# A change to a kernel

A Trainium2 kernel in Tile for eight cores. Each change is traced through the code before it is run; then its result is given, and at the end why.

## The inputs

From the reference program:

~~~python
D_MODEL = 2048
BATCH = 1
SEQ = 256
DEPTH = 1
HEAD_DIM = 128
NSA_HEADS = 8
NSA_KV_GROUPS = 2
NSA_HEADS_PER_GROUP = NSA_HEADS // NSA_KV_GROUPS
NSA_WIDTH = NSA_HEADS * HEAD_DIM
NSA_KV = NSA_KV_GROUPS * HEAD_DIM
NSA_BRANCHES = 3
CMP_BLOCK = 32
CMP_STRIDE = 16
CMP_HIDDEN = 512
SEL_BLOCK = 64
N_SELECT = 16
WINDOW = 512
DIFF_HEADS = 4
DIFF_QK_DIM = 128
DIFF_V_DIM = 2 * DIFF_QK_DIM
DIFF_WIDTH = DIFF_HEADS * DIFF_V_DIM
MIX_WIDTH = NSA_WIDTH + DIFF_WIDTH
IN_SIZES = (NSA_WIDTH,
            NSA_KV, NSA_KV,
            NSA_KV, NSA_KV,
            NSA_KV, NSA_KV,
            NSA_HEADS * NSA_BRANCHES,
            NSA_WIDTH,
            2 * DIFF_HEADS * DIFF_QK_DIM,
            2 * DIFF_HEADS * DIFF_QK_DIM,
            DIFF_WIDTH,
            DIFF_WIDTH)
IN_WIDTH = sum(IN_SIZES)
Q_BLOCK = 128
ROPE_THETA = 10000.0
NORM_EPS = 1e-6
SUBLN_EPS = 1e-5
NEG_INF = -1e30
FORCE_SCORE = 1e9
kernel_name = 'hymba_nsa_diffattn_hybrid'
def setup_float32(seed: int = 0) -> dict:
    key = jax.random.key(0)
    ks = jax.random.split(key, 16)
    f32 = jnp.float32
    nrm = lambda k, shape, s: jax.random.normal(k, shape, f32) * s
    return {
        'x': nrm(ks[0], (BATCH, SEQ, D_MODEL), 1.0),
        'norm_w': 1.0 + nrm(ks[1], (DEPTH, D_MODEL), 0.01),
        'w_in': nrm(ks[2], (DEPTH, D_MODEL, IN_WIDTH), D_MODEL ** -0.5),
        'cmp_pos': nrm(ks[3], (DEPTH, CMP_BLOCK, HEAD_DIM), 0.1),
        'cmp_k_w1': nrm(ks[4], (DEPTH, CMP_BLOCK * HEAD_DIM, CMP_HIDDEN), (CMP_BLOCK * HEAD_DIM) ** -0.5),
        'cmp_k_w2': nrm(ks[5], (DEPTH, CMP_HIDDEN, HEAD_DIM), CMP_HIDDEN ** -0.5),
        'cmp_v_w1': nrm(ks[6], (DEPTH, CMP_BLOCK * HEAD_DIM, CMP_HIDDEN), (CMP_BLOCK * HEAD_DIM) ** -0.5),
        'cmp_v_w2': nrm(ks[7], (DEPTH, CMP_HIDDEN, HEAD_DIM), CMP_HIDDEN ** -0.5),
        'lam_q1': nrm(ks[8], (DEPTH, DIFF_QK_DIM), 0.1),
        'lam_k1': nrm(ks[9], (DEPTH, DIFF_QK_DIM), 0.1),
        'lam_q2': nrm(ks[10], (DEPTH, DIFF_QK_DIM), 0.1),
        'lam_k2': nrm(ks[11], (DEPTH, DIFF_QK_DIM), 0.1),
        'subln_w': 1.0 + nrm(ks[12], (DEPTH, DIFF_V_DIM), 0.01),
        'w_out': nrm(ks[13], (DEPTH, MIX_WIDTH, D_MODEL), MIX_WIDTH ** -0.5),
        'final_norm_w': 1.0 + nrm(ks[14], (D_MODEL,), 0.01),
    }
def setup_float32(seed=0):
    import zlib
    import numpy as np
    out = dict(_drawn_inputs(seed))
    spreads = {}
    factors = {'norm_w': 8.0,
     'cmp_pos': 5.129,
     'lam_q1': 2.807,
     'lam_k1': 3.762,
     'lam_q2': 2.878,
     'subln_w': 8.0,
     'final_norm_w': 5.568}
    for name, (base, spread) in spreads.items():
        noise = np.random.default_rng([zlib.crc32(name.encode()), seed]).standard_normal(out[name].shape)
        drawn = base * np.exp(spread * noise) if base else spread * noise
        out[name] = __import__('jax').numpy.asarray(drawn.astype(out[name].dtype))
    for name, factor in factors.items():
        out[name] = (out[name] * factor).astype(out[name].dtype)
    return out
def setup_inputs():
    return {k: jnp.asarray(v).astype(jnp.bfloat16) for k, v in setup_float32(0).items()}
~~~

## The kernel

This version passes the check below.

~~~python
import ml_dtypes
import numpy as np
import concourse.bass as bass
from concourse import mybir
from concourse.masks import make_causal_mask, make_identity
from concourse.libnrt import PhysicalAddress, get_dma_mask_from_physical, logical_to_physical_core_id
from concourse.kernels.custom_comms.operand import DstId, remote_transfer
BF = mybir.dt.bfloat16
FH = mybir.dt.float16
F32 = mybir.dt.float32
ALU = mybir.AluOpType
ACT = mybir.ActivationFunctionType
AX = mybir.AxisListType
ALL = ("core_a", "core_b", "hbm")
SCALE = 128 ** -0.5
NEG = -1e30
K_C, Z_A, Q_B, V_B = 1024, 2584, 3608, 5656
def input_shard_spec():
    return {
        "w_out": (None, None, ALL),
        "cmp_k_w1": (None, ALL, None),
        "cmp_v_w1": (None, ALL, None),
        "cmp_k_w2": (None, ALL, None),
        "cmp_v_w2": (None, ALL, None),
        "cmp_pos": (None, ALL, None),
        "final_norm_w": (ALL,),
    }
def send_arms(tc, cc, sem, mk, local_sem, sent):
    start = list(sent)
    for arm in tc.SwitchCoreId([mybir.EngineType.Pool], n=256):
        me = arm.logical % 8
        base = arm.logical - me
        ps = arm.pa.phys
        todo = []
        for r, src, dst in mk(me):
            pd = logical_to_physical_core_id(base + r, arm.node_id_4 & 1, trn_type="TRN2")
            todo.append((pd, src, dst))
        if not todo:
            continue
        todo.sort(key=lambda z: bin(get_dma_mask_from_physical(ps, z[0])).count("1"))
        per, taken, transfers = 16 // len(todo), 0, []
        for pd, src, dst in todo:
            free = get_dma_mask_from_physical(ps, pd) & ~taken
            mine = [e for e in range(16) if free >> e & 1][:per]
            assert len(mine) == per
            mask = sum(1 << e for e in mine)
            taken |= mask
            pa = PhysicalAddress.from_phys(pd)
            transfers.append(
                remote_transfer(
                    dst_ids=[DstId(rid=pa.rid, pnc=pa.pnc)],
                    dma_engine_mask=mask,
                    remote_sem=sem.sem,
                    src=src,
                    dst=dst,
                )
            )
        cc.remote_dma_fused(transfers, local_sem=local_sem)
        sent[me] = start[me] + bin(taken).count("1")
def rope_table():
    pos = np.arange(256, dtype=np.float32)
    inv = (10000.0 ** (-np.arange(0, 128, 2, dtype=np.float32) / 128)).astype(np.float32)
    ang = pos[:, None] * inv[None, :]
    return by_partition(np.concatenate([np.cos(ang), np.sin(ang)], axis=1))
def by_partition(tab):
    return np.ascontiguousarray(tab.reshape(2, 128, -1).transpose(1, 0, 2)).astype(np.float16)
def kernel(tc, ins, outs):
    E = mybir.EngineType
    with (
        tc.sbuf_pool(name="big", bufs=1) as pool,
        tc.sbuf_pool(name="work", bufs=2) as work,
        tc.psum_pool(name="pp", bufs=4) as pp,
        tc.psum_pool(name="pm", bufs=4) as pm,
        tc.manual_schedule(engines={E.PE, E.Activation, E.DVE, E.Pool, E.SP}),
    ):
        hybrid(tc, ins, outs, pool, work, pp, pm)
def hybrid(tc, ins, outs, pool, work, pp, pm):
    nc = tc.nc
    v, s, pe, sy, gp = nc.vector, nc.scalar, nc.tensor, nc.sync, nc.gpsimd
    out = outs[0]
    groups = [list(range(8))]
    d_rope = nc.inline_tensor(rope_table(), name="rope")
    factors = np.zeros((8, 12), np.float32)
    for r in range(8):
        lo, hi = r % 2, r % 4 // 2
        rot_d, rot_a, rot_b = 1 - lo, SCALE * (1 - hi), SCALE if hi == 0 else 1.0
        factors[r, :9] = rot_d, -rot_d, lo, rot_a, -rot_a, hi, rot_b, -rot_b, NEG * (1 - lo)
    d_fac = nc.inline_tensor(factors, name="factors")
    def T(name, shape, dt):
        return pool.tile(shape, dt, name=name)
    X = T("X", [128, 2, 2048], BF)
    xr = ins["x"][0].rearrange("(a p) c -> p a c", p=128)
    NWr = T("NWr", [16, 128], BF)
    s.dma_start(out=NWr[:], in_=ins["norm_w"][0].rearrange("(k p) -> k p", p=128))
    def load_x(j):
        sy.dma_start(out=X[:, :, j * 512:(j + 1) * 512], in_=xr[:, :, j * 512:(j + 1) * 512])
    for j in range(3):
        load_x(j)
    IDB = T("IDB", [128, 128], BF)
    make_identity(nc, IDB[:])
    IDB = IDB[:]
    SMr = T("SMr", [8, 128], BF)
    gp.dma_start(out=SMr[0:4, :], in_=ins["cmp_pos"][0])
    for k, nm in enumerate(("lam_q1", "lam_q2", "lam_k1", "lam_k2")):
        gp.dma_start(out=SMr[4 + k:5 + k, :], in_=ins[nm][0:1, :])
    CAUS = T("CAUS", [128, 128], BF)
    make_causal_mask(nc, CAUS[:], NEG)
    CAUS = CAUS[:]
    CMSK = T("CMSK", [128, 2, 15], BF)
    gp.memset(CMSK[:], 0.0)
    for a in range(2):
        gp.affine_select(
            out=CMSK[:, a, :], in_=CMSK[:, a, :], compare_op=ALU.is_ge, fill=NEG,
            base=128 * a - 31, pattern=[[-16, 15]], channel_multiplier=1,
        )
    s.preload_act_table_set("natural_log_exp_and_others")
    WARM = T("WARM", [128, 512], BF)
    v.memset(WARM[:], 0.0)
    vpid = v.partition_id()
    gsel = v.snap(vpid // 4)
    xoff = v.snap(vpid * 256)
    def row_rsqrt(dst, ssq):
        s.activation(dst, ssq, ACT.Ln, scale=1.0 / 2048, bias=EPS[:])
        s.activation(dst, dst, ACT.Exp, scale=-0.5)
    EPS = T("EPS", [128, 1], F32)
    MHALF = T("MHALF", [128, 1], F32)
    v.memset(EPS[:], 1e-6)
    v.memset(MHALF[:], -0.5)
    sent = [0] * 8
    casts = []
    def keep_warm(n):
        w = pp.tile([128, 512], F32, name="warm", tag="proj")
        for _ in range(n):
            pe.matmul(w[:], WARM[:, 0:128], WARM[:], start=True, stop=True)
    W2K = T("W2K", [64, 128], BF)
    W2V = T("W2V", [64, 128], BF)
    SUBb = T("SUBb", [128, 256], BF)
    FNWb = T("FNWb", [128, 256], BF)
    pid = sy.partition_id()
    g4 = sy.snap(pid // 4)
    i4 = sy.snap(pid % 4)
    i_hi = sy.snap(i4 // 2)
    i_lo = sy.snap(i4 % 2)
    off_d = sy.snap(pid * 256 + K_C)
    w_in = ins["w_in"]
    def load_w(tile, off, parts, some=None):
        n = 16 // parts
        for h in some or range(parts):
            sy.dma_start(
                out=tile[:, h * n:(h + 1) * n, :],
                in_=w_in[0, h * n * 128:(h + 1) * n * 128, bass.ds(off, 256)].rearrange("(k p) c -> p k c", p=128),
            )
    WD = T("WD", [128, 16, 256], BF)
    WA = T("WA", [128, 16, 256], BF)
    WB = T("WB", [128, 16, 256], BF)
    hts = [pool.tile([128, 4, 256], FH, name=f"HT{j}", tag=f"ht{j}") for j in range(4)]
    WC = [pool.tile([128, 4, 256], BF, name=f"WC{j}", tag=f"wc{j}") for j in range(4)]
    TABD = T("TABD", [128, 2, 192], FH)
    TABA = T("TABA", [128, 2, 192], FH)
    TABB = T("TABB", [128, 2, 192], FH)
    ROPE = T("ROPE", [128, 2, 128], FH)
    FAC = T("FAC", [128, 12], F32)
    load_w(WD, off_d, 4, [0])
    load_x(3)
    load_w(WD, off_d, 4, [1, 2, 3])
    sy.dma_start(out=FAC[:], in_=d_fac[bass.ds(pid, 1), :].broadcast_to([128, 12]))
    sy.dma_start(out=ROPE[:], in_=d_rope[:, :, :])
    off_a = sy.snap(g4 * 512 + i_lo * 256 + i_hi * Z_A)
    load_w(WA, off_a, 4)
    off_b = sy.snap(g4 * 256 + i_lo * 512 + i_hi * 1024 + Q_B)
    off_c = sy.snap(g4 * 512 + i_lo * 256 + i_hi * 1024 + V_B)
    load_w(WB, off_b, 8, [0, 1, 2, 3])
    W1K = T("W1K", [128, 4, 512], BF)
    W1V = T("W1V", [128, 4, 512], BF)
    for W1, nm in ((W1K, "cmp_k_w1"), (W1V, "cmp_v_w1")):
        for r in range(4):
            sy.dma_start(out=W1[:, r, :], in_=ins[nm][0, r * 128:(r + 1) * 128, :])
    load_w(WB, off_b, 8, [4, 5, 6, 7])
    sy.dma_start(out=W2K[:], in_=ins["cmp_k_w2"][0])
    sy.dma_start(out=W2V[:], in_=ins["cmp_v_w2"][0])
    MSKD = T("MSKD", [128, 256], BF)
    for h in range(8):
        sy.dma_start(
            out=WC[h // 2][:, 2 * (h % 2):2 * (h % 2) + 2, :],
            in_=w_in[0, h * 256:(h + 1) * 256, bass.ds(off_c, 256)].rearrange("(k p) c -> p k c", p=128),
        )
    sy.dma_start(out=SUBb[:], in_=ins["subln_w"][0:1, :].broadcast_to([128, 256]))
    sy.dma_start(out=FNWb[:], in_=ins["final_norm_w"][:].rearrange("(o c) -> o c", o=1).broadcast_to([128, 256]))
    KC = T("KC", [128, 32, 4], FH)
    VCB = T("VCB", [128, 32, 4], FH)
    KS = T("KS", [128, 256], FH)
    KW = T("KW", [128, 256], FH)
    VS = T("VS", [128, 2, 128], FH)
    VW = T("VW", [128, 2, 128], FH)
    GR = T("GR", [128, 2, 3], FH)
    QA = T("QA", [128, 256], FH)
    ZA = T("ZA", [128, 256], FH)
    QB = T("QB", [128, 2, 128], FH)
    KB = T("KB", [128, 2, 256], FH)
    VB = T("VB", [128, 2, 256], FH)
    ZB = T("ZB", [128, 256], FH)
    HR = T("HR", [64, 8, 64], FH)
    CKR = T("CKR", [128, 8, 60], FH)
    MA = [T(f"MA{t}", [128, 8, 128], BF) for t in range(2)]
    MB = [T(f"MB{h}", [128, 8, 128], BF) for h in range(2)]
    YR = [T(f"YR{t}", [128, 8, 256], BF) for t in range(2)]
    QR = [T(f"QR{t}", [128, 9, 2], F32) for t in range(2)]
    shared = [KC[:, 0:30, :], VCB[:, 0:30, :], HR[:], CKR[:], MA[0][:], MA[1][:], MB[0][:], MB[1][:], YR[0][:], YR[1][:], QR[0][:, 0:8], QR[1][:, 0:8]]
    shared += [b[:] for b in (KS, KW, VS, VW, GR, QA, ZA, QB, KB, VB, ZB)]
    with tc.collective(replica_groups=groups, shared_outs=shared, sems=19) as cc:
        s_cmp, s_kv, s_a, s_b, s_c, s_h, s_ck = cc.sems[:7]
        s_ma, s_mb, s_y, s_q = cc.sems[7:9], cc.sems[9:11], cc.sems[11:15], cc.sems[15:17]
        l_send, l_cast = cc.sems[17:19]
        def broadcast(dst, src, sem, **how):
            n = cc.remote_dma_broadcast_einops(dst, src, remote_sem=sem, local_sem=l_cast, **how)
            cc.wait_inc(sem, n, acquire=[dst])
            casts.append(src)
        IDH = T("IDH", [128, 128], FH)
        NW = T("NW", [128, 16], F32)
        ONES = T("ONES", [128, 128], F32)
        v.memset(ONES[:], 1.0)
        v.memset(KC[:, 31, :], 0.0)
        for t in range(2):
            v.memset(QR[t][:, 8, :], 0.5e-6)
        v.memset(VCB[:, 30:32, :], 0.0)
        SSP = T("SSP", [128, 2, 4], F32)
        junk = T("junk", [128, 2048], BF)
        junk2 = T("junk2", [128, 2048], BF)
        def squares(c):
            lo, hi = 512 * c, 512 * c + 512
            s.activation(junk[:, lo:hi], X[:, 0, lo:hi], ACT.Square, accum_out=SSP[:, 0, c:c + 1])
            v.scalar_tensor_tensor(
                junk2[:, lo:hi], X[:, 1, lo:hi], 1.0, X[:, 1, lo:hi], ALU.mult, ALU.mult, accum_out=SSP[:, 1, c:c + 1]
            )
        keep_warm(5)
        squares(0)
        nwp = pm.tile([128, 16], BF, name="nwp", tag="m")
        pe.transpose(nwp[:], NWr[:], IDB[0:16, 0:16])
        v.tensor_copy(NW[:], nwp[:])
        def project(W, pss, q, parts=4, ts=(0, 1)):
            n = 16 // parts
            for t in ts:
                for k in range(n * q, n * q + n):
                    pe.matmul(
                        pss[t][:, 0:256], HT[k // 4][:, k % 4, t * 128:(t + 1) * 128], (W[:, k, :] if W is not WC else W[k // 4][:, k % 4, :]),
                        start=(k == 0), stop=(k == 15),
                    )
        def accs(name):
            return [pp.tile([128, 512], F32, name=name, tag="proj") for _ in range(2)]
        psd = accs("psd")
        HT = hts
        SSQ = T("SSQ", [128, 2], F32)
        RS = T("RS", [128, 2], F32)
        for j in range(4):
            for kk in range(2):
                ps = pm.tile([128, 2, 256], BF, name="xt", tag="m")
                for k2 in range(2):
                    k = 4 * j + 2 * kk + k2
                    for t in range(2):
                        pe.transpose(ps[:, k2, t * 128:(t + 1) * 128], X[:, t, k * 128:(k + 1) * 128], IDB)
                for k2 in range(2):
                    k = 4 * j + 2 * kk + k2
                    if kk == 0:
                        v.tensor_scalar_mul(HT[j][:, 2 * kk + k2, :], ps[:, k2, :], NW[:, k:k + 1])
                    else:
                        s.activation(HT[j][:, 2 * kk + k2, :], ps[:, k2, :], ACT.Copy, scale=NW[:, k:k + 1])
            if j >= 1:
                squares(j)
            if j >= 2:
                project(WD, psd, j - 2)
        v.reduce_sum(SSQ[:], SSP[:], axis=AX.X)
        row_rsqrt(RS[:], SSQ[:])
        def evac(pss, dst, t):
            s.activation(dst[:, :, t, :], pss[t][:, 0:256].rearrange("p (g d) -> p g d", g=2), ACT.Copy, scale=RS[:, t:t + 1])
        def table(TAB, k, add=None):
            if add is None:
                v.tensor_scalar_mul(TAB[:, :, 0:64], ROPE[:, :, 0:64], FAC[:, k:k + 1])
            else:
                v.tensor_scalar(TAB[:, :, 0:64], ROPE[:, :, 0:64], FAC[:, k:k + 1], FAC[:, add:add + 1], ALU.mult, ALU.add)
            v.tensor_scalar_mul(TAB[:, :, 64:128], ROPE[:, :, 64:128], FAC[:, k + 1:k + 2])
            v.tensor_scalar_mul(TAB[:, :, 128:192], ROPE[:, :, 64:128], FAC[:, k:k + 1])
        def rope_parts(xh, TAB, between=None):
            t1s = [work.tile([128, 2, 128], FH, name="t1", tag=f"t1_{t}") for t in range(2)]
            t2s = [work.tile([128, 2, 128], FH, name="t2", tag=f"t2_{t}") for t in range(2)]
            for t in range(2):
                x4 = xh[:, :, t, :].rearrange("p g (f d) -> p g f d", f=2)
                cosb = TAB[:, t, 0:64].unsqueeze(1).unsqueeze(1).broadcast_to([128, 2, 2, 64])
                v.tensor_mul(t1s[t][:].rearrange("p g (f d) -> p g f d", f=2), x4, cosb)
                t24 = t2s[t][:].rearrange("p g (f d) -> p g f d", f=2)
                for f in range(2):
                    sinb = TAB[:, t, 64 + 64 * f:128 + 64 * f].unsqueeze(1).broadcast_to([128, 2, 64])
                    v.tensor_mul(t24[:, :, f, :], x4[:, :, 1 - f, :], sinb)
                if t == 0 and between:
                    between()
            for t in range(2):
                v.tensor_add(t1s[t][:], t1s[t][:], t2s[t][:])
            return t1s
        def rope_t(parts):
            pts = []
            for h in range(2):
                pt = pm.tile([128, 256], FH, name="ropeT", tag="m")
                pts.append(pt)
                for t in range(2):
                    pe.transpose(pt[:, t * 128:(t + 1) * 128], parts[t][:, h, :], IDH[:])
            return pts
        project(WD, psd, 2)
        v.tensor_copy(IDH[:], IDB)
        XC = T("XC", [128, 2, 256], BF)
        v.tensor_copy(XC[:], X[:, :, bass.ds(xoff, 256)])
        project(WD, psd, 3)
        TD = T("TD", [128, 2, 256], FH)
        TDP = T("TDP", [128, 4, 16, 2, 4], FH)
        VD = T("VD", [128, 2, 2, 128], FH)
        GS = T("GS", [128, 8, 2, 3], FH)
        table(TABD, 0, 2)
        for t in range(2):
            evac(psd, VD, t)
        s.preload_act_table_set("exp_and_others")
        pd_ = rope_parts(VD, TABD)
        psa = accs("psa")
        project(WA, psa, 0)
        project(WA, psa, 1)
        smp = pm.tile([128, 8], BF, name="smp", tag="m")
        pe.transpose(smp[:], SMr[:], IDB[0:8, 0:8])
        SM = T("SM", [128, 8], F32)
        v.tensor_copy(SM[:], smp[:])
        gp.tensor_copy(KC[:, 30, :], SM[:, 0:4])
        gp.tensor_copy(VCB[:, 30, :], SM[:, 0:4])
        LAMP = T("LAMP", [128, 2], F32)
        gp.tensor_mul(LAMP[:], SM[:, 4:6], SM[:, 6:8])
        pt = rope_t(pd_)
        v.tensor_copy(TDP[:, :, :, 0, :], pt[0][:].rearrange("p (n q r) -> p q n r", q=4, r=4))
        s.copy(TDP[:, :, :, 1, :], pt[1][:].rearrange("p (n q r) -> p q n r", q=4, r=4))
        for g in range(2):
            s.copy(TD[:, g, :], pt[g][:])
        v.tensor_copy(GS[:], VD[:, 0, :, 0:24].rearrange("p t (h b) -> p h t b", b=3))
        table(TABA, 3, 5)
        table(TABB, 6)
        v.tensor_scalar_mul(MSKD[:, 0:128], CAUS, FAC[:, 0:1])
        v.tensor_scalar(MSKD[:, 128:256], CAUS, FAC[:, 2:3], FAC[:, 8:9], ALU.mult, ALU.add)
        def send_cmp(me):
            if me > 1:
                return []
            dst = KC if me == 0 else VCB
            return [
                (r, TDP[:, r % 4, r // 4:r // 4 + 15, :, :].rearrange("p n g r -> p (n g) r"), dst[:, 0:30, :])
                for r in range(8)
            ]
        def send_kv(me):
            if me in (2, 4):
                return [(r, TD[:, r // 4, :], (KS if me == 2 else KW)[:]) for r in range(8)]
            if me in (3, 5):
                return [(r, VD[:, r // 4, :, :], (VS if me == 3 else VW)[:]) for r in range(8)]
            if me == 6:
                return [(r, GS[:, r, :, :], GR[:]) for r in range(8)]
            return []
        send_arms(tc, cc, s_cmp, send_cmp, l_send, sent)
        cc.wait_inc(s_cmp, 4, acquire=[KC[:, 0:30, :], VCB[:, 0:30, :]])
        send_arms(tc, cc, s_kv, send_kv, l_send, sent)
        cc.wait_inc(s_kv, 10, acquire=[KS[:], KW[:], VS[:], VW[:], GR[:]])
        project(WA, psa, 2)
        project(WA, psa, 3)
        TA = T("TA", [128, 2, 256], FH)
        XA = T("XA", [128, 2, 2, 128], FH)
        for t in range(2):
            evac(psa, XA, t)
        pa_ = rope_parts(XA, TABA)
        psb = accs("psb")
        project(WB, psb, 0)
        project(WB, psb, 1)
        pt = rope_t(pa_)
        lps = pm.tile([128, 2], F32, name="lps", tag="m")
        pe.matmul(lps[:], ONES[:], LAMP[:], start=True, stop=True)
        s.copy(TA[:, 0, :], pt[0][:])
        v.tensor_copy(TA[:, 1, :], pt[1][:])
        LE = T("LE", [128, 2], F32)
        s.activation(LE[:], lps[:], ACT.Exp)
        NLAM = T("NLAM", [128, 1], F32)
        def send_a(me):
            g, i = me // 4, me % 4
            dst = QA if i < 2 else ZA
            return [(4 * g + 2 * (i % 2) + h, TA[:, h, :], dst[:]) for h in range(2)]
        send_arms(tc, cc, s_a, send_a, l_send, sent)
        cc.wait_inc(s_a, 16, acquire=[QA[:], ZA[:]])
        HS = T("HS", [64, 8, 64], FH)
        hpk = pm.tile([64, 512], F32, name="hpk", tag="m")
        hpv = pm.tile([64, 512], F32, name="hpv", tag="m")
        for r in range(4):
            pe.matmul(hpk[0:32, :], KC[:, :, r], W1K[:, r, :], start=(r == 0), stop=(r == 3))
        v.tensor_copy(HS[0:32].rearrange("p a b -> p (a b)"), hpk[0:32, :])
        for r in range(4):
            pe.matmul(hpv[32:64, :], VCB[:, :, r], W1V[:, r, :], start=(r == 0), stop=(r == 3))
        s.copy(HS[32:64].rearrange("p a b -> p (a b)"), hpv[32:64, :])
        broadcast(HR[:], HS[:], s_h, rearrange="R P S F -> S P R F")
        G = T("G", [128, 2, 3], F32)
        v.tensor_sub(NLAM[:], LE[:, 1:2], LE[:, 0:1])
        IDL = T("IDL", [128, 128], F32)
        v.tensor_scalar_add(NLAM[:], NLAM[:], -0.2)
        v.tensor_scalar_mul(IDL[:], IDH[:], NLAM[:])
        s.activation(G[:], GR[:], ACT.Tanh, scale=0.5)
        v.tensor_scalar(G[:], G[:], 0.25, 0.25, ALU.mult, ALU.add)
        def nsa_scores(K):
            sc = pm.tile([128, 512], F32, name="sc", tag="m")
            pe.matmul(sc[:, 0:128], QA[:, 0:128], K[:, 0:128], start=True, stop=False)
            pe.matmul(sc[:, 0:128], IDB, CAUS, start=False, stop=True)
            pe.matmul(sc[:, 128:384], QA[:, 128:256], K[:, 0:256], start=True, stop=False)
            pe.matmul(sc[:, 256:384], IDB, CAUS, start=False, stop=True)
            return sc
        spans = ((0, 128), (128, 384))
        stm = T("stm", [128, 2, 2], F32)
        sts = T("sts", [128, 2, 2], F32)
        stf = T("stf", [128, 2, 2], F32)
        def nsa_max(sc, i):
            for t, (a, b) in enumerate(spans):
                v.reduce_max(stm[:, i, t:t + 1], sc[:, a:b], axis=AX.X, negate=True)
        def nsa_exp(sc, i, P):
            for t, (a, b) in enumerate(spans):
                s.activation(P[:, a:b], sc[:, a:b], ACT.Exp, bias=stm[:, i, t:t + 1], accum_out=sts[:, i, t:t + 1])
        def nsa_factor(i):
            v.reciprocal(stf[:, i, :], sts[:, i, :])
            v.tensor_mul(stf[:, i, :], stf[:, i, :], G[:, :, 1 + i])
        def nsa_scale(mul, i, P):
            for t, (a, b) in enumerate(spans):
                mul(P[:, a:b], P[:, a:b], stf[:, i, t:t + 1])
        def transposed(P, n, name, ps, tag):
            pt = ps.tile([128, 128 * n], FH, name="ptT", tag=tag)
            for b in range(n):
                pe.transpose(pt[:, b * 128:(b + 1) * 128], P[:, b * 128:(b + 1) * 128], IDH[:])
            PT = T("PT" + name, [128, 128 * n], FH)
            return pt, PT
        project(WB, psb, 2)
        scs = nsa_scores(KS)
        scw = nsa_scores(KW)
        Ps = T("Ps", [128, 384], FH)
        Pw = T("Pw", [128, 384], FH)
        nsa_max(scs, 0)
        nsa_exp(scs, 0, Ps)
        nsa_max(scw, 1)
        project(WB, psb, 3)
        XB = T("XB", [128, 2, 2, 128], FH)
        for t in range(2):
            evac(psb, XB, t)
        nsa_factor(0)
        TZA = T("TZA", [128, 256], F32)
        GZA = T("GZA", [128, 256], F32)
        TB = T("TB", [128, 2, 256], FH)
        htp = pp.tile([64, 64], F32, name="htp", tag="proj")
        for r in range(8):
            pe.matmul(htp[:], HR[:, r, :], IDH[0:64, 0:64], start=(r == 0), stop=(r == 7))
        HP = T("HP", [64, 2], F32)
        v.tensor_copy(HP[:], htp[:].rearrange("p (a b) -> p a b", a=2)[:, :, 30])
        HB = T("HB", [64, 2, 30], F32)
        for m in range(2):
            v.tensor_scalar_add(HB[:, m, :], htp[:, 32 * m:32 * m + 30], HP[:, m:m + 1])
        HSG = T("HSG", [64, 2, 30], F32)
        HBH = T("HBH", [64, 2, 30], FH)
        s.activation(HSG[:], HB[:], ACT.Tanh, scale=0.5)
        nsa_exp(scw, 1, Pw)
        def gate_hidden():
            v.scalar_tensor_tensor(HBH[:], HSG[:], 1.0, HB[:], ALU.add, ALU.mult)
        pb_ = rope_parts(XB, TABB, gate_hidden)
        s.activation(TZA[:], ZA[:], ACT.Tanh, scale=0.5)
        psc = accs("psc")
        project(WC, psc, 0, 8)
        project(WC, psc, 1, 8)
        project(WC, psc, 2, 8)
        ckp = pp.tile([128, 64], F32, name="ckp", tag="proj")
        pe.matmul(ckp[:, 0:30], W2K[:], HBH[:, 0, :], start=True, stop=True)
        pe.matmul(ckp[:, 30:60], W2V[:], HBH[:, 1, :], start=True, stop=True)
        project(WC, psc, 3, 8)
        CKS = T("CKS", [128, 60], FH)
        v.tensor_scalar_mul(CKS[:], ckp[:, 0:60], 0.5)
        nsa_scale(v.tensor_scalar_mul, 0, Ps)
        pt = rope_t(pb_)
        s.copy(TB[:, 0, :], pt[0][:])
        v.tensor_copy(TB[:, 1, :], pt[1][:])
        project(WC, psc, 2)
        def send_b(me):
            g, i = me // 4, me % 4
            res = []
            for h in range(2):
                for q in range(2):
                    dst = 4 * g + 2 * h + q
                    if i < 2:
                        res.append((dst, TB[:, h, q * 128:(q + 1) * 128], QB[:, i, :]))
                    else:
                        res.append((dst, TB[:, h, :], KB[:, i - 2, :]))
            return res
        broadcast(CKR[:], CKS[:], s_ck, repeat="R p f -> S p R f")
        send_arms(tc, cc, s_b, send_b, l_send, sent)
        cc.wait_inc(s_b, 16, acquire=[QB[:], KB[:]])
        sd = T("sd", [128, 8], F32)
        PD = T("PD", [128, 2, 256], FH)
        def max_d(m):
            v.reduce_max(sd[:, m:m + 1], scd[m][:], axis=AX.X, negate=True)
        def exp_d(m):
            s.activation(PD[:, m, :], scd[m][:], ACT.Exp, bias=sd[:, m:m + 1], accum_out=sd[:, 2 + m:3 + m])
        v.scalar_tensor_tensor(GZA[:], TZA[:], 1.0, ZA[:], ALU.add, ALU.mult)
        v.reciprocal(stf[:, 1, :], sts[:, 1, :])
        CKH = T("CKH", [128, 2, 15], FH)
        with nc.allow_low_precision("eight partials"):
            v.tensor_reduce(
                CKH[:],
                CKR[:].rearrange("p r (k n g) -> p k n g r", k=2, g=2)[:, :, :, bass.ds(gsel, 1), :].rearrange("p k n g r -> p k n (g r)"),
                AX.X, ALU.add,
            )
        project(WC, psc, 6, 8, [0])
        scc = pm.tile([128, 2, 15], F32, name="scc", tag="m")
        for t in range(2):
            pe.matmul(scc[:, t, :], QA[:, t * 128:(t + 1) * 128], CKH[:, 0, :], start=True, stop=False)
            pe.matmul(scc[:, t, :], IDB, CMSK[:, t, :], start=False, stop=True)
        project(WC, psc, 6, 8, [1])
        project(WC, psc, 7, 8)
        sm = T("sm", [128, 8], F32)
        PC = T("PC", [128, 2, 15], FH)
        v.reduce_max(sm[:, 0:2], scc[:], axis=AX.X, negate=True)
        v.tensor_mul(stf[:, 1, :], stf[:, 1, :], G[:, :, 2])
        v.tensor_scalar_min(sm[:, 0:2], sm[:, 0:2], 1e20)
        nsa_scale(v.tensor_scalar_mul, 1, Pw)
        for t in range(2):
            s.activation(PC[:, t, :], scc[:, t, :], ACT.Exp, bias=sm[:, t:t + 1], accum_out=sm[:, 2 + t:3 + t])
        VC2 = T("VC2", [128, 2, 256], FH)
        s.activation(VC2[:, 0, :], psc[0][:, 0:256], ACT.Copy, scale=RS[:, 0:1])
        v.tensor_scalar_mul(VC2[:, 1, :], psc[1][:, 0:256], RS[:, 1:2])
        def send_c(me):
            g, i = me // 4, me % 4
            res = []
            for q in range(2):
                dst = 4 * g + 2 * (i % 2) + q
                if i < 2:
                    res.append((dst, VC2[:], VB[:]))
                else:
                    res.append((dst, VC2[:, q, :], ZB[:]))
            return res
        send_arms(tc, cc, s_c, send_c, l_send, sent)
        cc.wait_inc(s_c, 16, acquire=[VB[:], ZB[:]])
        scd = []
        for m in range(2):
            scm = pm.tile([128, 256], F32, name="scd", tag="m")
            scd.append(scm)
            pe.matmul(scm[:], QB[:, m, :], KB[:, m, :], start=True, stop=False)
            pe.matmul(scm[:], IDB, MSKD[:], start=False, stop=True)
        pts, PTS = transposed(Ps, 3, "s", pm, "m")
        vcp = pp.tile([128, 128], FH, name="vcp", tag="proj")
        pe.transpose(vcp[0:15, :], CKH[:, 1, :], IDH[:])
        ptw, PTW = transposed(Pw, 3, "w", pp, "proj")
        keep_warm(2)
        DG = T("DG", [128, 2, 128], FH)
        VCM = T("VCM", [128, 128], FH)
        v.tensor_scalar_max(sm[:, 2:4], sm[:, 2:4], 1e-30)
        max_d(0)
        v.reciprocal(sm[:, 4:6], sm[:, 2:4])
        max_d(1)
        exp_d(0)
        exp_d(1)
        v.tensor_mul(sm[:, 4:6], sm[:, 4:6], G[:, :, 0])
        v.tensor_copy(PTS[:], pts[:])
        for t in range(2):
            v.tensor_scalar_mul(PC[:, t, :], PC[:, t, :], sm[:, 4 + t:5 + t])
        s.copy(PTW[:], ptw[:])
        v.reciprocal(sd[:, 4:6], sd[:, 2:4])
        v.tensor_copy(VCM[0:15, :], vcp[0:15, :])
        v.tensor_scalar_mul(DG[:, 0, :], IDH[:], sd[:, 4:5])
        v.tensor_scalar_mul(DG[:, 1, :], IDL[:], sd[:, 5:6])
        pcp = pm.tile([128, 256], FH, name="pcp", tag="m")
        for t in range(2):
            pe.transpose(pcp[0:15, t * 128:(t + 1) * 128], PC[:, t, :], IDH[:])
        PCT = T("PCT", [128, 256], FH)
        v.tensor_copy(PCT[0:15, :], pcp[0:15, :])
        ob = pp.tile([128, 512], F32, name="ob", tag="proj")
        v.memset(ob[:, 256:257], 16 * 1e-5 ** 0.5)
        adp = pm.tile([128, 256], F32, name="adp", tag="m")
        for b in range(2):
            for m in range(2):
                pe.matmul(adp[:, b * 128:(b + 1) * 128], PD[:, m, b * 128:(b + 1) * 128], DG[:, m, :], start=(m == 0), stop=(m == 1))
        ADT = T("ADT", [128, 256], FH)
        TZB = T("TZB", [128, 256], F32)
        ZSB = T("ZSB", [128, 256], F32)
        GZB = T("GZB", [128, 256], F32)
        s.copy(ADT[:], adp[:])
        s.activation(TZB[:], ZB[:], ACT.Tanh, scale=0.5)
        gp.tensor_mul(ZSB[:], ZB[:], SUBb[:])
        oa = pm.tile([128, 256], F32, name="oa", tag="m")
        pe.matmul(oa[:], VS[:, 0, :], PTS[:, 0:256], start=True, stop=False)
        pe.matmul(oa[:, 128:256], VS[:, 1, :], PTS[:, 256:384], start=False, stop=False)
        pe.matmul(oa[:], VW[:, 0, :], PTW[:, 0:256], start=False, stop=False)
        pe.matmul(oa[:, 128:256], VW[:, 1, :], PTW[:, 256:384], start=False, stop=False)
        pe.matmul(oa[:], VCM[0:15, :], PCT[0:15, :], start=False, stop=True)
        for b in range(2):
            pe.matmul(ob[:, 0:256], ADT[:, b * 128:(b + 1) * 128], VB[:, b, :], start=(b == 0), stop=(b == 1))
        so = T("so", [128, 4], F32)
        junk3 = T("junk3", [128, 257], F32)
        MBT = T("MBT", [128, 256], BF)
        DGB = T("DGB", [128, 128], FH)
        s.activation(junk3[:], ob[:, 0:257], ACT.Square, scale=1.0 / (16 * 0.4), accum_out=so[:, 0:1])
        WO = []
        wor = ins["w_out"][0].rearrange("(k p) c -> p k c", p=128)
        for j, tag in enumerate(("ht2", "ht3", "wc3", "ht1")):
            w = pool.tile([128, 4, 256], BF, name=f"WO{j}", tag=tag)
            WO.append(w)
            for h in range(2):
                sy.dma_start(out=w[:, 2 * h:2 * h + 2, :], in_=wor[:, 4 * j + 2 * h:4 * j + 2 * h + 2, :])
        for t in range(2):
            mas = T(f"MAS{t}", [128, 128], BF)
            v.tensor_mul(mas[:], oa[:, t * 128:(t + 1) * 128], GZA[:, t * 128:(t + 1) * 128])
            broadcast(MA[t][:], mas[:], s_ma[t], repeat="R p f -> S p R f")
        gp.tensor_tensor(so[:, 3:4], so[:, 0:1], MHALF[:], ALU.pow)
        v.scalar_tensor_tensor(GZB[:], TZB[:], 1.0, ZSB[:], ALU.add, ALU.mult)
        v.tensor_mul(MBT[:], ob[:, 0:256], GZB[:])
        v.tensor_scalar_mul(DGB[:], IDH[:], so[:, 3:4])
        keep_warm(3)
        pso = [accs("pso") for _ in range(2)]
        def cols(c):
            return slice(c * 128, (c + 1) * 128)
        for t in range(2):
            for c in range(2):
                pe.matmul(pso[t][c][:, 0:128], IDB, XC[:, t, cols(c)], start=True, stop=False)
        MBS = []
        for h in range(2):
            mbp = pm.tile([128, 128], F32, name="mbp", tag="m")
            pe.matmul(mbp[:], MBT[:, h * 128:(h + 1) * 128], DGB[:], start=True, stop=True)
            mbs = T(f"MBS{h}", [128, 128], BF)
            if h == 0:
                v.tensor_copy(mbs[:], mbp[:])
            else:
                s.copy(mbs[:], mbp[:])
            broadcast(MB[h][:], mbs[:], s_mb[h], repeat="R p f -> S p R f")
        def out_proj_a(t, c, some=range(8)):
            for r in some:
                pe.matmul(pso[t][c][:, 0:128], MA[t][:, r, :], WO[r // 4][:, r % 4, cols(c)], start=False, stop=False)
        def out_proj_b(h, t, c):
            for hd in range(4):
                pe.matmul(
                    pso[t][c][:, 0:128], MB[h][:, 2 * hd + t, :], WO[2 + hd // 2][:, 2 * (hd % 2) + h, cols(c)],
                    start=False, stop=(h == 1 and hd == 3),
                )
        fs = T("fs", [128, 2, 2], F32)
        YS = [T(f"YS{t}", [128, 256], BF) for t in range(2)]
        QS = [T(f"QS{t}", [128, 2], F32) for t in range(2)]
        def finish(t, c):
            v.tensor_mul(YS[t][:, cols(c)], pso[t][c][:, 0:128], FNWb[:, cols(c)])
            jy = work.tile([128, 128], F32, name="jy", tag="jy")
            s.activation(jy[:], pso[t][c][:, 0:128], ACT.Square, scale=2048 ** -0.5, accum_out=QS[t][:, c:c + 1])
        def send_q(t):
            broadcast(QR[t][:, 0:8], QS[t][:], s_q[t], repeat="R p f -> S p R f")
        def row_scale(t):
            v.reduce_sum(fs[:, t, 0:1], QR[t][:].rearrange("p r o -> p (r o)"), axis=AX.X)
            gp.tensor_tensor(fs[:, t, 1:2], fs[:, t, 0:1], MHALF[:], ALU.pow)
        def send_y(t, u, YS):
            broadcast(YR[t][:, :, cols(u)], YS[:, cols(u)], s_y[2 * t + u], repeat="R p f -> S p R f")
        out_proj_a(0, 0)
        out_proj_a(0, 1)
        out_proj_a(1, 0)
        out_proj_a(1, 1, range(4))
        out_proj_b(0, 0, 0)
        out_proj_b(0, 0, 1)
        out_proj_a(1, 1, range(4, 6))
        out_proj_b(1, 0, 0)
        out_proj_b(1, 0, 1)
        finish(0, 0)
        send_y(0, 0, YS[0])
        finish(0, 1)
        send_q(0)
        send_y(0, 1, YS[0])
        out_proj_b(0, 1, 0)
        out_proj_b(1, 1, 0)
        out_proj_a(1, 1, range(6, 8))
        out_proj_b(0, 1, 1)
        out_proj_b(1, 1, 1)
        finish(1, 0)
        send_y(1, 0, YS[1])
        finish(1, 1)
        row_scale(0)
        send_q(1)
        send_y(1, 1, YS[1])
        O = [T(f"O{t}", [128, 8, 256], BF) for t in range(2)]
        def scaled(t, a, e, on_act=False):
            f = fs[:, t, 1:2]
            if on_act:
                s.activation(O[t][:, a:e], YR[t][:, a:e, :], ACT.Copy, scale=f)
            else:
                v.tensor_scalar_mul(O[t][:, a:e], YR[t][:, a:e, :], f)
        def store(t, a, e):
            sy.dma_start(
                out=out[0, t * 128:t * 128 + 128, a * 256:e * 256],
                in_=O[t][:, a:e, :].rearrange("p r c -> p (r c)"),
            )
        scaled(0, 0, 3)
        store(0, 0, 3)
        scaled(0, 6, 8, True)
        scaled(0, 3, 6)
        store(0, 3, 8)
        row_scale(1)
        scaled(1, 0, 3)
        store(1, 0, 3)
        scaled(1, 6, 8, True)
        scaled(1, 3, 6)
        store(1, 3, 8)
        for arm in tc.SwitchCoreId([mybir.EngineType.Pool], n=256):
            cc.wait_inc(l_send, sent[arm.logical % 8], block_collective=True)
        cc.wait_inc(l_cast, len(casts) * nc.gpsimd.remote_dma_broadcast_local_sem_inc, block_collective=True)
~~~

## The check

Each version is built for the chip and then run in the instruction-level simulator with its race detector on. The run must end, and the outputs must be finite and agree with the reference within bounds. A version can fail by a data race, a semaphore race, a deadlock, NaN or inf, wrong values, a read of memory that it has not written, or a refusal by the build. The simulator fills memory that was never written with NaN and refuses most reads of bytes that still belong to an earlier tile. Tile gives a tile its slot at its first write; tiles of one tag take their slots in the order in which the code first writes them, while other ready work may be reordered; a deadlock over slots is found when the kernel is built. The race detector takes semaphore waits and drains, with what follows from them, as order. Queue order serves between TensorE's matmuls and transposes, except in the row-tile case below; on another engine it does not order a compute instruction's write after an earlier compute instruction's read, whatever the distance. It also counts as data races, when nothing orders them, two engines on one PSUM bank and 32-partition quadrant, reads included; two matmuls from different row tiles of one tiling mode into one bank and quadrant; and two Pool instructions in which different Q7 cores both read or both write the same 16 partitions, the cores being counted from each operand's start partition. A wait on an engine's compute instruction covers its earlier compute instructions. Most reads of SBUF or PSUM bytes last written under another tensor's name are refused, padding included.

## Change 1, to the kernel above

~~~diff
--- before.py
+++ after.py
@@ -80,11 +80,11 @@
     out = outs[0]
     groups = [list(range(8))]
     d_rope = nc.inline_tensor(rope_table(), name="rope")
-    factors = np.zeros((8, 12), np.float32)
+    factors = np.zeros((8, 8), np.float32)
     for r in range(8):
         lo, hi = r % 2, r % 4 // 2
         rot_d, rot_a, rot_b = 1 - lo, SCALE * (1 - hi), SCALE if hi == 0 else 1.0
-        factors[r, :9] = rot_d, -rot_d, lo, rot_a, -rot_a, hi, rot_b, -rot_b, NEG * (1 - lo)
+        factors[r] = rot_d, -rot_d, lo, rot_a, -rot_a, hi, rot_b, -rot_b
     d_fac = nc.inline_tensor(factors, name="factors")
     def T(name, shape, dt):
         return pool.tile(shape, dt, name=name)
@@ -106,6 +106,13 @@
     CAUS = T("CAUS", [128, 128], BF)
     make_causal_mask(nc, CAUS[:], NEG)
     CAUS = CAUS[:]
+    MBASE = T("MBASE", [128, 320], BF)
+    gp.memset(MBASE[:], 0.0)
+    for rows in (128, 64):
+        gp.affine_select(
+            out=MBASE[0:rows], in_=MBASE[0:rows], compare_op=ALU.is_ge, fill=NEG,
+            base=rows, pattern=[[-1, 320]], channel_multiplier=1,
+        )
     CMSK = T("CMSK", [128, 2, 15], BF)
     gp.memset(CMSK[:], 0.0)
     for a in range(2):
@@ -159,11 +166,11 @@
     TABA = T("TABA", [128, 2, 192], FH)
     TABB = T("TABB", [128, 2, 192], FH)
     ROPE = T("ROPE", [128, 2, 128], FH)
-    FAC = T("FAC", [128, 12], F32)
+    FAC = T("FAC", [128, 8], F32)
     load_w(WD, off_d, 4, [0])
     load_x(3)
     load_w(WD, off_d, 4, [1, 2, 3])
-    sy.dma_start(out=FAC[:], in_=d_fac[bass.ds(pid, 1), :].broadcast_to([128, 12]))
+    sy.dma_start(out=FAC[:], in_=d_fac[bass.ds(pid, 1), :].broadcast_to([128, 8]))
     sy.dma_start(out=ROPE[:], in_=d_rope[:, :, :])
     off_a = sy.snap(g4 * 512 + i_lo * 256 + i_hi * Z_A)
     load_w(WA, off_a, 4)
@@ -336,8 +343,8 @@
         v.tensor_copy(GS[:], VD[:, 0, :, 0:24].rearrange("p t (h b) -> p h t b", b=3))
         table(TABA, 3, 5)
         table(TABB, 6)
-        v.tensor_scalar_mul(MSKD[:, 0:128], CAUS, FAC[:, 0:1])
-        v.tensor_scalar(MSKD[:, 128:256], CAUS, FAC[:, 2:3], FAC[:, 8:9], ALU.mult, ALU.add)
+        v.tensor_scalar_mul(MSKD[:], MBASE[:, 64:320], FAC[:, 0:1])
+        v.scalar_tensor_tensor(MSKD[:], MBASE[:, 0:256], FAC[:, 2:3], MSKD[:], ALU.mult, ALU.add)
         def send_cmp(me):
             if me > 1:
                 return []
@@ -482,7 +489,8 @@
                 for q in range(2):
                     dst = 4 * g + 2 * h + q
                     if i < 2:
-                        res.append((dst, TB[:, h, q * 128:(q + 1) * 128], QB[:, i, :]))
+                        src = TB[:, h, :].rearrange("p (t q j) -> p t q j", t=2, q=2)[:, :, q, :]
+                        res.append((dst, src, QB[:, i, :].rearrange("p (t j) -> p t j", t=2)))
                     else:
                         res.append((dst, TB[:, h, :], KB[:, i - 2, :]))
             return res
@@ -530,7 +538,8 @@
                 if i < 2:
                     res.append((dst, VC2[:], VB[:]))
                 else:
-                    res.append((dst, VC2[:, q, :], ZB[:]))
+                    for t in range(2):
+                        res.append((dst, VC2[64 * q:64 * q + 64, t, :], ZB[64 * t:64 * t + 64]))
             return res
         send_arms(tc, cc, s_c, send_c, l_send, sent)
         cc.wait_inc(s_c, 16, acquire=[VB[:], ZB[:]])
@@ -615,25 +624,27 @@
         for t in range(2):
             for c in range(2):
                 pe.matmul(pso[t][c][:, 0:128], IDB, XC[:, t, cols(c)], start=True, stop=False)
-        MBS = []
+        mbp = pm.tile([128, 2, 128], F32, name="mbp", tag="m")
         for h in range(2):
-            mbp = pm.tile([128, 128], F32, name="mbp", tag="m")
-            pe.matmul(mbp[:], MBT[:, h * 128:(h + 1) * 128], DGB[:], start=True, stop=True)
-            mbs = T(f"MBS{h}", [128, 128], BF)
-            if h == 0:
-                v.tensor_copy(mbs[:], mbp[:])
+            pe.matmul(mbp[:, h, :], MBT[:, h * 128:(h + 1) * 128], DGB[:], start=True, stop=True)
+        for t in range(2):
+            mbs = T(f"MBS{t}", [128, 2, 64], BF)
+            half = mbp[:, :, 64 * t:64 * t + 64]
+            if t == 0:
+                v.tensor_copy(mbs[:], half)
             else:
-                s.copy(mbs[:], mbp[:])
-            broadcast(MB[h][:], mbs[:], s_mb[h], repeat="R p f -> S p R f")
+                s.copy(mbs[:], half)
+            broadcast(MB[t][:], mbs[:].rearrange("p h j -> p (h j)"), s_mb[t], repeat="R p f -> S p R f")
         def out_proj_a(t, c, some=range(8)):
             for r in some:
                 pe.matmul(pso[t][c][:, 0:128], MA[t][:, r, :], WO[r // 4][:, r % 4, cols(c)], start=False, stop=False)
-        def out_proj_b(h, t, c):
+        def out_proj_b(t, c):
             for hd in range(4):
-                pe.matmul(
-                    pso[t][c][:, 0:128], MB[h][:, 2 * hd + t, :], WO[2 + hd // 2][:, 2 * (hd % 2) + h, cols(c)],
-                    start=False, stop=(h == 1 and hd == 3),
-                )
+                for h in range(2):
+                    pe.matmul(
+                        pso[t][c][:, 0:128], MB[t][:, 2 * hd:2 * hd + 2, 64 * h:64 * h + 64],
+                        WO[2 + hd // 2][:, 2 * (hd % 2) + h, cols(c)], start=False, stop=(h == 1 and hd == 3),
+                    )
         fs = T("fs", [128, 2, 2], F32)
         YS = [T(f"YS{t}", [128, 256], BF) for t in range(2)]
         QS = [T(f"QS{t}", [128, 2], F32) for t in range(2)]
@@ -652,25 +663,20 @@
         out_proj_a(0, 1)
         out_proj_a(1, 0)
         out_proj_a(1, 1, range(4))
-        out_proj_b(0, 0, 0)
-        out_proj_b(0, 0, 1)
-        out_proj_a(1, 1, range(4, 6))
-        out_proj_b(1, 0, 0)
-        out_proj_b(1, 0, 1)
+        out_proj_b(0, 0)
         finish(0, 0)
         send_y(0, 0, YS[0])
+        out_proj_b(0, 1)
         finish(0, 1)
         send_q(0)
         send_y(0, 1, YS[0])
-        out_proj_b(0, 1, 0)
-        out_proj_b(1, 1, 0)
-        out_proj_a(1, 1, range(6, 8))
-        out_proj_b(0, 1, 1)
-        out_proj_b(1, 1, 1)
+        out_proj_b(1, 0)
+        out_proj_a(1, 1, range(4, 8))
+        out_proj_b(1, 1)
         finish(1, 0)
         send_y(1, 0, YS[1])
+        row_scale(0)
         finish(1, 1)
-        row_scale(0)
         send_q(1)
         send_y(1, 1, YS[1])
         O = [T(f"O{t}", [128, 8, 256], BF) for t in range(2)]
~~~

### Trace

1. The hunks in order.
 - Factors and `FAC` go from 12 columns to 8, and column 8 is dropped.
 - A new tile `MBASE` [128,320] BF gets one Pool memset and two `affine_select`.
 - `MSKD` is built from `MBASE` by two DVE instructions.
 - `send_b`: the QB source becomes [128,2,64].
 - `send_c`: each ZB send becomes two 64-partition transfers.
 - `mbp` becomes one [128,2,128] F32 tile, tag "m". `MBS{t}`, `MB[t]` and `s_mb[t]` are now indexed by token block.
 - `out_proj_b(t, c)` uses a stationary operand [128,2,64].
 - The tail order changes, and `row_scale(0)` moves ahead of `finish(1, 1)`.

2. Factors. `factors[r]` takes eight values: rot_d, -rot_d, lo, rot_a, -rot_a, hi, rot_b, -rot_b. The reads are `table(TABD, 0, 2)` at 0, 1, 2; `table(TABA, 3, 5)` at 3, 4, 5; `table(TABB, 6)` at 6, 7; and MSKD at 0 and 2. Index 8 has no reader left. The DMA broadcasts to [128, 8], which matches the tile.

3. MBASE contents. The memset writes all 320 columns on 128 partitions. With rows=128 the condition 128 + p - c >= 0 keeps c <= 128 + p. With rows=64 partitions 0..63 keep c <= 64 + p. The second select reads NEG where the first left it, and those columns lie inside its own masked range. So p<64 ends with c <= 64+p, and p>=64 with c <= 128+p.
 Could the three Pool instructions count as different Q7 cores on the same partitions? All operands start at partition 0, so partition 16k belongs to core k in each.

4. MSKD against the new row order. A core with q = lo should hold token 128t+64q+j in row p = 64t+j.
 - lo=0: factor 0 is 1, the columns are 64+k. p=0 gives k<=0. p=63 gives k<=63. p=64 gives 64+k <= 192, so k<=128. p=127 gives k<=191. The tokens are 0, 63, 128, 191.
 - lo=1: the columns are k. p=0 gives k<=64, p=64 gives k<=192, p=127 gives k<=255. The tokens are 64, 192, 255.
 The other term is 0 times -1e30, which is a finite -0, so no NaN arises. The second instruction reads `MSKD[:]` in place with identical addressing. Both tensor inputs and the scalar start at partition 0, and Tile orders it after the first write. MBASE was written on Pool long before, with a tracked dependency.

5. send_b. `TB[:, h, :]` viewed as (t q j) at fixed q gives columns 128t+64q+j, and the destination column is 64t+j. Both sides are [128,2,64]. Each sender still has 4 transfers, so per = 4. Each core receives from four senders i=0..3 of its group, and 4 x 4 = 16 meets `cc.wait_inc(s_b, 16...)`. KB is unchanged.

6. send_c counts. i<2 has 2 transfers with 8 engines each. i>=2 now has 4 transfers, so per = 4, two to each destination. A destination gets 8 from the VB sender and 4+4 from the ZB sender, 16 as the wait asks.
 Can `assert len(mine) == per` fail? The sort key depends only on the destination and the sort is stable, so unless the other destination ties, equal destinations stay adjacent; with a tie the append order keeps them adjacent too. The two takes of 4 are then exactly the earlier take of 8, and the second destination likewise. `taken` has 16 bits, so `l_send` also agrees with its final wait.

7. send_c data. ZB row 64t+j receives `VC2[64 * q + j, t, :]`, which is token 128t+64q+j. The two destination slices, 0:64 and 64:128, are disjoint and cover ZB. A DMA may change partitions, and dim 0 steps single rows on both sides. The source [64,256] matches the destination. Whether the fused call accepts one destination twice is not printed; the lines show separate transfer objects with disjoint masks.

8. mbp. [128,2,128] F32 is 1024 bytes, inside one bank. Does the second `start=True` damage half 0? The Trainium skill's PSUM page says such a matmul clears bits over the bank, not data. Half 0 is a finished single matmul with nothing left to accumulate, so its data stays.
 Both matmuls precede the reads of `half`, which spans both.

9. Now DVE copies columns 0:64 and ACT columns 64:128 of the same bank, where earlier there were two tiles. Are the two reads a bank conflict? Nothing in the values orders them. Both are accesses of the one tile `mbp`, and Tile serialises any same-bank pair of two engines within a tensor, reads included. The same tracking covers the DVE and ACT reads of each `pso[t][c]` in `finish`. So this becomes a wait and not a race.

10. Slots. Tag "m" has 4 slots. Before `mbp` come pcp, adp and oa, each read by an instruction already issued: PCT, ADT and the `mas` products. One tile replaces two, so pressure falls. Tag "proj" is unchanged: `ob` is read by MBT before the pso tiles are needed. In SBUF the growth is 640 bytes from MBASE, and the MBS tiles stay at 256 bytes each.

11. Broadcast. `mbs` is [128,2,64] and its (h j) view is contiguous [128,128]. `MB[t][:, r, 64h+j]` then holds sender r's half h at token block t. There are still two broadcasts on `s_mb[0]` and `s_mb[1]`, so `casts` has the same length. Each acquires the whole `MB[t][:]`, which all eight senders fill.

12. out_proj_b. The stationary operand `MB[t][:, 2 * hd:2 * hd + 2, 64 * h:64 * h + 64]` has 2 x 64 = 128 columns, (q, j) to output partition 64q+j, which is token 128t+64q+j. The core for head hd and half q is 2hd+q, as `dst = 4 * g + 2 * h + q` gives. The weight row tile is k = 8+2hd+h: hd=0,h=0 gives WO[2][0]; hd=3,h=1 gives WO[3][3], k=15. Dim 0 is 128 partitions and the later dims step inside the row. Eight matmuls run per (t,c), and `stop` falls on the last.

13. Coverage of accumulations. pso[1][1] gets r=0..3, then 4..7, then out_proj_b(1, 1). The other three get all eight first. Each has its `start=True` only in the XC matmul, in its own bank.

14. Tail order. Does moving `row_scale(0)` up make a cycle? Its reduce needs QR[0] from all cores, and each core's `send_q(0)` follows only `finish(0, 0)` and `finish(0, 1)`. Pool issues send_q(0), send_y(0,1) and send_y(1,0) before the pow, and none of them needs fs. `finish(1, 1)` merely waits behind the reduce on DVE, so the graph stays acyclic.

15. Weighing. No fault was found. The riskiest new access is the DVE and ACT pair on the `mbp` bank, closed by both being accesses of one tile. Lesser doubts are the two-block stationary operand and two transfers to one destination, neither contradicted by a printed line. The row permutation agrees at mask, QB, ZB and output. The forecast is a pass.

Verdict before the run: it passes the check (chance of passing: 84 in 100).

### Result

The version was refused by the build.

~~~text
AssertionError: expected contiguous dims after the partition dim: ap=[[512, 128], [128, 2], [1, 64]]
~~~

## Why change 1 failed

Another version passed the same check. Against the failing version:

~~~diff
--- before.py
+++ after.py
@@ -209,7 +209,7 @@
     HR = T("HR", [64, 8, 64], FH)
     CKR = T("CKR", [128, 8, 60], FH)
     MA = [T(f"MA{t}", [128, 8, 128], BF) for t in range(2)]
-    MB = [T(f"MB{h}", [128, 8, 128], BF) for h in range(2)]
+    MB = [T(f"MB{t}", [128, 2, 8, 64], BF) for t in range(2)]
     YR = [T(f"YR{t}", [128, 8, 256], BF) for t in range(2)]
     QR = [T(f"QR{t}", [128, 9, 2], F32) for t in range(2)]
     shared = [KC[:, 0:30, :], VCB[:, 0:30, :], HR[:], CKR[:], MA[0][:], MA[1][:], MB[0][:], MB[1][:], YR[0][:], YR[1][:], QR[0][:, 0:8], QR[1][:, 0:8]]
@@ -489,8 +489,9 @@
                 for q in range(2):
                     dst = 4 * g + 2 * h + q
                     if i < 2:
-                        src = TB[:, h, :].rearrange("p (t q j) -> p t q j", t=2, q=2)[:, :, q, :]
-                        res.append((dst, src, QB[:, i, :].rearrange("p (t j) -> p t j", t=2)))
+                        for t in range(2):
+                            n = t * 128 + q * 64
+                            res.append((dst, TB[:, h, n:n + 64], QB[:, i, t * 64:t * 64 + 64]))
                     else:
                         res.append((dst, TB[:, h, :], KB[:, i - 2, :]))
             return res
@@ -634,7 +635,7 @@
                 v.tensor_copy(mbs[:], half)
             else:
                 s.copy(mbs[:], half)
-            broadcast(MB[t][:], mbs[:].rearrange("p h j -> p (h j)"), s_mb[t], repeat="R p f -> S p R f")
+            broadcast(MB[t][:], mbs[:], s_mb[t], repeat="R p h f -> S p h R f")
         def out_proj_a(t, c, some=range(8)):
             for r in some:
                 pe.matmul(pso[t][c][:, 0:128], MA[t][:, r, :], WO[r // 4][:, r % 4, cols(c)], start=False, stop=False)
@@ -642,7 +643,7 @@
             for hd in range(4):
                 for h in range(2):
                     pe.matmul(
-                        pso[t][c][:, 0:128], MB[t][:, 2 * hd:2 * hd + 2, 64 * h:64 * h + 64],
+                        pso[t][c][:, 0:128], MB[t][:, h, 2 * hd:2 * hd + 2, :].rearrange("p q j -> p (q j)"),
                         WO[2 + hd // 2][:, 2 * (hd % 2) + h, cols(c)], start=False, stop=(h == 1 and hd == 3),
                     )
         fs = T("fs", [128, 2, 2], F32)
~~~

The message prints a partition step of 512 over 128 partitions, then two blocks 128 elements apart, each 64 elements long. `TB` is `[128, 2, 256]`, a 512-element row, and the new source `TB[:, h, :].rearrange("p (t q j) -> p t q j", t=2, q=2)[:, :, q, :]` is exactly that pattern: fixing `q` keeps 64 of every 128 elements, so a 64-element gap lies between the two runs. The rule, from the message, is that the dims after the partition dim must be contiguous. The operand goes through `send_arms` to `remote_transfer`, built in the arm of every core with `i < 2`; the message names no line, but this source has no other use in the printed code. The other candidates do not fit: the QB destination has a 256-element row and its two runs touch, `VC2[64 * q:64 * q + 64, t, :]` covers 64 partitions, the stationary slice of `MB[t]` has a 1024-element row, and `half` is read unchanged in the version that passed.

The repair's `for t in range(2)` with `TB[:, h, n:n + 64]` sends each run as its own transfer. This cures it, because each source is now one run of 64 elements, and the same bytes arrive at `QB[:, i, t * 64:t * 64 + 64]`. The count holds: 8 transfers at 2 engines each, so each destination still gets 4 from that sender and 16 over four senders. The repair's other lines give `MB[t]` a layout in which the stationary operand is contiguous; the message does not concern them, and whether the two-block operand of step 12 would have been accepted is not shown. The earlier slice `TB[:, h, q * 128:(q + 1) * 128]` was one contiguous run.

On a chip. The build refuses this version, so no program exists and nothing reaches a chip.

The trace in hindsight. Step 5 went wrong. It took "columns 128t+64q+j" correctly, then stopped at "Both sides are [128,2,64]" and counted semaphore increments. Matching shapes were assumed to make the source a legal remote operand; its strides were never written out. With 512 elements per row, fixed q gives step 128 over runs of 64, a gap that the destination's step of 64 lacks.

The printed code gave a hint: every source in the other sends, such as `VD[:, r // 4, :, :]`, `GS[:, r, :, :]` and the `TDP` slice in `send_cmp`, is one unbroken run per partition even where it has several dims. `send_b` was the only transfer to break that pattern. Step 7 checked partitions and shape for `send_c`, whose operands are contiguous.

Step 10 omitted that `FAC` shrinks by 16 bytes, which changes nothing. Step 15 ranked the DVE and ACT reads of `mbp` as the riskiest access and the send sources not at all. The passing version keeps those two reads.

To carry over. When a change reslices the source of a `remote_transfer`, write out its step and count per dim: the message shows that the dims after the partition dim must form one contiguous run, which equal shapes on both sides do not show. The run does not show the same rule for every destination: in the version that passed, each sender's broadcast into `MB[t]` lands in two runs that start 512 elements apart.
